# Extend the Strassen down-projection to half the columns of each MLP's first row block

A Trainium2 kernel in raw Bass, reviewed for correctness before it was run.

## The reference

~~~python
import jax, jax.numpy as jnp
from jax import lax
import numpy as np
D_MODEL = 1024
BATCH = 1
SEQ = 1024
DEPTH = 2
DEC_BATCH = 1
DEC_SEQ = 32
PAST_LEN = 256
CHUNK = 64
A_CHUNK = 128
D_A = D_MODEL // 2
A_HEADS = 4
A_HEAD_DIM = D_A // A_HEADS
D_B = D_MODEL // 2
B_HEADS = 8
B_HEAD_DIM = D_B // B_HEADS
B_CONV = 4
LRU_C = 8.0
D_C = D_MODEL
C_CONV = 3
D_FF = 4 * D_MODEL
N_EVEN = (DEPTH + 1) // 2
N_ODD = DEPTH // 2
D_IN_EVEN = 2 * D_A + 2 * D_B
EPS = 1e-6
kernel_name = "hybrid_gmlp_rglru_shortconv_stream_step"
def rmsnorm(x, g):
    xf = x.astype(jnp.float32)
    y = xf * lax.rsqrt(jnp.mean(xf * xf, axis=-1, keepdims=True) + EPS)
    return (y * g.astype(jnp.float32)).astype(x.dtype)
def causal_dwconv(x, buf, w):
    width = w.shape[0]
    T = x.shape[1]
    xf = jnp.concatenate([buf.astype(x.dtype), x], axis=1)
    y = w[0] * xf[:, 0:T]
    for k in range(1, width):
        y = y + w[k] * xf[:, k:k + T]
    return y, xf[:, -(width - 1):]
def spatial_gating(u, v, w_s, b_s):
    bsz, T, _ = v.shape
    L = min(T, A_CHUNK)
    n = T // L
    pos = jnp.arange(L)
    mask = (pos[None, :] // CHUNK) <= (pos[:, None] // CHUNK)
    w = jnp.where(mask[None], w_s[:, :L, :L], 0).astype(v.dtype)
    vc = v.reshape(bsz, n, L, A_HEADS, A_HEAD_DIM)
    s = jnp.einsum('hij,bnjhc->bnihc', w, vc) + b_s[:, :L].T[None, None, :, :, None].astype(v.dtype)
    return u * s.reshape(bsz, T, D_A)
def rg_lru(x, h0, wa, ba, wx, bx, lam):
    bsz, T, _ = x.shape
    xh = x.reshape(bsz, T, B_HEADS, B_HEAD_DIM)
    r = jax.nn.sigmoid((jnp.einsum('bthi,hij->bthj', xh, wa).reshape(bsz, T, D_B) + ba).astype(jnp.float32))
    ig = jax.nn.sigmoid((jnp.einsum('bthi,hij->bthj', xh, wx).reshape(bsz, T, D_B) + bx).astype(jnp.float32))
    log_a = -LRU_C * r * jax.nn.softplus(-lam.astype(jnp.float32))
    a = jnp.exp(log_a)
    bterm = jnp.sqrt(-jnp.expm1(2.0 * log_a)) * ig * x.astype(jnp.float32)
    def combine(p, q):
        a1, b1 = p
        a2, b2 = q
        return a1 * a2, a2 * b1 + b2
    a_cum, b_cum = lax.associative_scan(combine, (a, bterm), axis=1)
    h = b_cum + a_cum * h0.astype(jnp.float32)[:, None]
    return h.astype(x.dtype), h[:, -1].astype(x.dtype)
def mixer_even(h, conv_buf, h0, w_in, v_gain, w_s, b_s, conv_w, conv_b, wa, ba, wx, bx, lam, w_out):
    z = h @ w_in
    u, v, xb, gb = jnp.split(z, [D_A, 2 * D_A, 2 * D_A + D_B], axis=-1)
    u = jax.nn.gelu(u)
    v = rmsnorm(jax.nn.gelu(v), v_gain)
    a_out = spatial_gating(u, v, w_s, b_s)
    xc, new_buf = causal_dwconv(xb, conv_buf, conv_w)
    hr, h_last = rg_lru(xc + conv_b, h0, wa, ba, wx, bx, lam)
    b_out = hr * jax.nn.gelu(gb)
    out = jnp.concatenate([a_out, b_out], axis=-1) @ w_out
    return out, v, new_buf, h_last
def mixer_odd(h, conv_buf, w_in, conv_w, w_out):
    bg, cg, xv = jnp.split(h @ w_in, 3, axis=-1)
    y, new_buf = causal_dwconv(cg * xv, conv_buf, conv_w)
    return (bg * y) @ w_out, new_buf
def trunk(x, b_conv, b_h, c_conv, p):
    v_rows, b_conv_new, b_h_new, c_conv_new = [], [], [], []
    for l in range(DEPTH):
        hn = rmsnorm(x, p['norm_mix_pre'][l])
        if l % 2 == 0:
            e = l // 2
            m, v, bc, bh = mixer_even(hn, b_conv[e], b_h[e], p['w_in_even'][e], p['a_v_gain'][e],
                                      p['a_w_s'][e], p['a_b_s'][e], p['b_conv_w'][e], p['b_conv_b'][e],
                                      p['b_wa'][e], p['b_ba'][e], p['b_wx'][e], p['b_bx'][e],
                                      p['b_lambda'][e], p['w_out_even'][e])
            v_rows.append(v)
            b_conv_new.append(bc)
            b_h_new.append(bh)
        else:
            o = l // 2
            m, cc = mixer_odd(hn, c_conv[o], p['c_w_in'][o], p['c_conv_w'][o], p['c_w_out'][o])
            c_conv_new.append(cc)
        x = x + rmsnorm(m, p['norm_mix_post'][l])
        hn = rmsnorm(x, p['norm_ffn_pre'][l])
        f = jnp.square(jax.nn.relu(hn @ p['mlp_up'][l])) @ p['mlp_down'][l]
        x = x + rmsnorm(f, p['norm_ffn_post'][l])
    return x, jnp.stack(v_rows), jnp.stack(b_conv_new), jnp.stack(b_h_new), jnp.stack(c_conv_new)
def setup_inputs(seed: int = 0) -> dict:
    key = jax.random.key(seed)
    ks = jax.random.split(key, 32)
    nrm = lambda k, shape, s: jax.random.normal(k, shape, jnp.float32) * s
    gain = lambda k, shape: 1.0 + 0.05 * jax.random.normal(k, shape, jnp.float32)
    a_init = jax.random.uniform(ks[19], (N_EVEN, D_B), jnp.float32, 0.9, 0.999)
    return {
        'x_prompt': nrm(ks[0], (BATCH, SEQ, D_MODEL), 1.0),
        'x_sample': nrm(ks[1], (DEC_BATCH, DEC_SEQ, D_MODEL), 1.0),
        'cache_b_conv': nrm(ks[2], (N_EVEN, DEC_BATCH, B_CONV - 1, D_B), 1.0),
        'state_b_h': nrm(ks[3], (N_EVEN, DEC_BATCH, D_B), 0.5),
        'cache_c_conv': nrm(ks[4], (N_ODD, DEC_BATCH, C_CONV - 1, D_C), 1.0),
        'norm_mix_pre': gain(ks[5], (DEPTH, D_MODEL)),
        'norm_mix_post': gain(ks[6], (DEPTH, D_MODEL)),
        'norm_ffn_pre': gain(ks[7], (DEPTH, D_MODEL)),
        'norm_ffn_post': gain(ks[8], (DEPTH, D_MODEL)),
        'w_in_even': nrm(ks[9], (N_EVEN, D_MODEL, D_IN_EVEN), D_MODEL ** -0.5),
        'a_v_gain': gain(ks[10], (N_EVEN, D_A)),
        'a_w_s': nrm(ks[11], (N_EVEN, A_HEADS, A_CHUNK, A_CHUNK), A_CHUNK ** -0.5),
        'a_b_s': 1.0 + 0.1 * jax.random.normal(ks[12], (N_EVEN, A_HEADS, A_CHUNK), jnp.float32),
        'b_conv_w': nrm(ks[13], (N_EVEN, B_CONV, D_B), B_CONV ** -0.5),
        'b_conv_b': nrm(ks[14], (N_EVEN, D_B), 0.01),
        'b_wa': nrm(ks[15], (N_EVEN, B_HEADS, B_HEAD_DIM, B_HEAD_DIM), B_HEAD_DIM ** -0.5),
        'b_ba': nrm(ks[16], (N_EVEN, D_B), 0.1),
        'b_wx': nrm(ks[17], (N_EVEN, B_HEADS, B_HEAD_DIM, B_HEAD_DIM), B_HEAD_DIM ** -0.5),
        'b_bx': nrm(ks[18], (N_EVEN, D_B), 0.1),
        'b_lambda': jnp.log(a_init) - jnp.log1p(-a_init),
        'w_out_even': nrm(ks[20], (N_EVEN, D_A + D_B, D_MODEL), (D_A + D_B) ** -0.5),
        'c_w_in': nrm(ks[21], (N_ODD, D_MODEL, 3 * D_C), D_MODEL ** -0.5),
        'c_conv_w': nrm(ks[22], (N_ODD, C_CONV, D_C), C_CONV ** -0.5),
        'c_w_out': nrm(ks[23], (N_ODD, D_C, D_MODEL), D_C ** -0.5),
        'mlp_up': nrm(ks[24], (DEPTH, D_MODEL, D_FF), D_MODEL ** -0.5),
        'mlp_down': nrm(ks[25], (DEPTH, D_FF, D_MODEL), D_FF ** -0.5),
    }
def reference(x_prompt, x_sample, cache_b_conv, state_b_h, cache_c_conv,
              norm_mix_pre, norm_mix_post, norm_ffn_pre, norm_ffn_post,
              w_in_even, a_v_gain, a_w_s, a_b_s, b_conv_w, b_conv_b, b_wa, b_ba, b_wx, b_bx,
              b_lambda, w_out_even, c_w_in, c_conv_w, c_w_out, mlp_up, mlp_down):
    p = dict(norm_mix_pre=norm_mix_pre, norm_mix_post=norm_mix_post,
             norm_ffn_pre=norm_ffn_pre, norm_ffn_post=norm_ffn_post,
             w_in_even=w_in_even, a_v_gain=a_v_gain, a_w_s=a_w_s, a_b_s=a_b_s,
             b_conv_w=b_conv_w, b_conv_b=b_conv_b, b_wa=b_wa, b_ba=b_ba, b_wx=b_wx, b_bx=b_bx,
             b_lambda=b_lambda, w_out_even=w_out_even, c_w_in=c_w_in, c_conv_w=c_conv_w,
             c_w_out=c_w_out, mlp_up=mlp_up, mlp_down=mlp_down)
    dt = x_prompt.dtype
    zb = jnp.zeros((N_EVEN, BATCH, B_CONV - 1, D_B), dt)
    zh = jnp.zeros((N_EVEN, BATCH, D_B), dt)
    zc = jnp.zeros((N_ODD, BATCH, C_CONV - 1, D_C), dt)
    y_prompt, _, bconv_p, bh_p, cconv_p = trunk(x_prompt, zb, zh, zc, p)
    y_sample, v_s, bconv_s, bh_s, cconv_s = trunk(x_sample, cache_b_conv, state_b_h, cache_c_conv, p)
    return (y_prompt, y_sample, v_s, bconv_p, bh_p, cconv_p, bconv_s, bh_s, cconv_s)
_drawn_inputs = setup_inputs
def setup_inputs(seed=0):
    import zlib
    import numpy as np
    out = dict(_drawn_inputs(seed))
    spreads = {}
    factors = {}
    for name, (base, spread) in spreads.items():
        noise = np.random.default_rng([zlib.crc32(name.encode()), seed]).standard_normal(out[name].shape)
        drawn = base * np.exp(spread * noise) if base else spread * noise
        out[name] = __import__('jax').numpy.asarray(drawn.astype(out[name].dtype))
    for name, factor in factors.items():
        out[name] = (out[name] * factor).astype(out[name].dtype)
    return out
~~~

## The kernel before

This version passed the check below.

Parts that the change does not touch are left out, as marked.

~~~python
from collections import namedtuple
from contextlib import ExitStack
import concourse.bass as bass
from concourse import mybir
P = 128
D = 1024
SEQ = 1024
DEC = 32
TOK = SEQ + DEC
NT = 3
TT = TOK // NT
TS = TOK
XS = TOK
KC = D // P
FF = 4096
GROUPS = FF // D
HALF = D // 2
HC = HALF // P
EPS = 1e-6
CB = 4
CC = 3
QUAD = 32
NJ = TT // QUAD
NB = 6
HT = TOK // 2
QT = HT // 2
SC = 4
WS = 28 * P
FORMS = 7 * 2 * P
M0, M1 = 6, 7
V_GAIN, V_CONV_B, V_BIAS, V_LAMBDA, V_H0 = 0, 64, 80, 92, 96
V_CONV_C, V_VALUE, V_ROWS = 100, 124, 128
G_MIX_PRE, G_FFN_PRE, G_MIX_POST, G_FFN_POST = 0, 2, 4, 6
PRE_GAIN = [G_MIX_PRE, G_FFN_PRE, G_MIX_PRE + 1, G_FFN_PRE + 1]
POST_GAIN = [G_MIX_POST, G_FFN_POST, G_MIX_POST + 1, G_FFN_POST + 1]
T_CONV_B, T_H, T_CONV_C, T_COLS = 0, 24, 32, 64
LB = (CB - 1) + SEQ + (CB - 1) + DEC
LV = LB - (CB - 1)
LT = LV // 3
LS = SEQ + CB - 1
PB = (CC - 1) + SEQ + (CC - 1) + DEC
PS = SEQ + CC - 1
F32 = mybir.dt.float32
F32R = mybir.dt.float32r
ALU = mybir.AluOpType
ACT = mybir.ActivationFunctionType
# ... lines 47 to 49 left out
PRODUCT = {"s1": (A11, "B11", "A", 0, 0), "s2": (A12, "B21", "B", 0, 0), "s3": (S4, "B22", "C", 0, 1),
           "s4": (A22, "T4", "A", 1, 0), "s5": (S1, "T1", "C", 1, 1), "s6": (S2, "T2", "A", 0, 1),
           "s7": (S3, "T3", "A", 1, 1)}
CHAIN_START = ("s1", "s2", "s5")
PAIR_ORDER = ([("s1", 0), ("s5", 0), ("s1", 1), ("s2", 0), ("s6", 0), ("s3", 0), ("s7", 0), ("s5", 1), ("s4", 0),
               ("s6", 1), ("s2", 1), ("s7", 1), ("s3", 1), ("s4", 1)],
              [("s1", 0), ("s5", 0), ("s6", 0), ("s2", 0), ("s7", 0), ("s3", 0), ("s1", 1), ("s4", 0), ("s5", 1),
               ("s6", 1), ("s2", 1), ("s7", 1), ("s3", 1), ("s4", 1)])
EVEN_COLS = [8, 9, 10, 11, 4, 5, 6, 7, 12, 13, 14, 15, 0, 1, 2, 3]
EVEN_KINDS = ["xb"] * 4 + ["v"] * 4 + ["gb"] * 4 + ["u"] * 4
ROTATING = ("p0", "p1", "p2")
def plan():
    units, loads, starts, outs, ups, groups = [], [], [], [], [], []
    freed = {s: None for s in ROTATING}
    def oldest():
        return min(ROTATING, key=lambda s: -1 if freed[s] is None else freed[s])
    def load(name, row, col, slot, free, pair=False, duo=False):
        loads.append([name, row, col, slot, free, None, pair, duo])
        return len(loads) - 1
    def use(l, t, src, kind, m):
        if loads[l][5] is None:
            loads[l][5] = len(units)
        units.append(Unit(l, t, src, kind, m))
        if loads[l][3] in freed:
            freed[loads[l][3]] = len(units) - 1
    def panel(name, row, col, src, kind, m, slot=None, free=None):
        if slot is None:
            slot = oldest()
# ... lines 78 to 81 left out
    def tile_block(panels, src, slots):
# ... lines 83 to 89 left out
        for t in range(NT):
            for l, (name, row, col, kind, m) in zip(ls, panels):
                use(l, t, src, kind, m)
    def out_group(name, row, kind):
        x_done = len(units) - 1 if kind != "dn3" else ups[-1]
        outs.append(len(units))
# ... lines 96 to 103 left out
    def half_down(l):
# ... lines 105 to 113 left out
        tile_block([(("mlp_down", l), 3 * D, m, "dn3", m) for m in range(4, 8)], "H",
                   [(None, None)] * 3 + [("x", len(units) - 1)])
    def last_down(l, row):
        x_done = len(units) - 1
        outs.append(len(units))
# ... lines 119 to 122 left out
                free = freed[slot]
                freed[slot] = len(units) + 100
            else:
                slot, free = (("hc", groups[-1] + 27), ("x", x_done))[m // 2 - 2]
            ls.append(load(("mlp_down", l), row, m, slot, free, duo=True))
        for t in range(NT):
            for m in range(8):
                use(ls[m // 2], t, "H", "dn3", m)
    def strassen_down(l, row):
        groups.append(len(units))
        for h in range(1 if (l, row) == (0, 3 * D) else 2):
            pair = []
            for kind, p in PAIR_ORDER[h]:
                if p == len(pair):
                    slot = oldest()
                    pair.append(load(("mlp_down", l), row, 2 * (2 * h + p), slot, freed[slot], True))
                    freed[slot] = len(units) + 100
                use(pair[p], 0, "H", kind, 2 * h + p)
    def mlp(l):
        starts.append(len(units))
        tile_block([(("mlp_up", l), 0, m, "up", m) for m in range(4)], "X", entry())
        for m in range(0, 8, 2):
            slot = oldest()
            i = load(("mlp_down", l), 0, m, slot, freed[slot], duo=True)
            for h in range(2):
                for t in range(NT):
                    use(i, t, "H", "dn0", m + h)
        for g in range(1, 7 if l == 1 else 7):
            for j in range(SC):
                slot = oldest()
                i = load(("mlp_up", l), 0, SC * g + j, slot, freed[slot])
                for t in ((0, 1, 2) if j < 2 else (2, 1, 0)):
                    use(i, t, "X", "us", j)
            strassen_down(l, SC * g * P)
        if l == 0:
            for m in range(SC, KC):
                panel(("mlp_up", l), 0, 3 * KC + m, "X", "up", m)
# ... lines 160 to 176 left out
               "X", entry())
    panel(w, 0, 0, "X", "k0", 0)
    panel(w, 0, 1, "X", "k0", 1)
    for c in range(2, KC):
        panel(w, 0, KC + c, "X", "k1", c)
        panel(w, 0, 2 * KC + c, "X", "k2", c)
        panel(w, 0, c, "X", "k0", c)
    out_group(("c_w_out", 0), 0, "oo")
    mlp(1)
    return units, [Load(*l) for l in loads], starts, outs, groups
def up_pieces(u):
    if u.kind == "up":
        return [(0, TT, None, None)]
    if u.t == 1:
        return [(0, HT - TT, 0, TT), (HT - TT, TT, 1, 0)]
    return [(0, TT, 0, 0) if u.t == 0 else (0, TT, 1, 2 * TT - HT)]
def tile_pieces(t):
    lo, hi = t * TT, (t + 1) * TT
    if hi <= SEQ:
        return [(0, TT, lo, False)]
    return [(0, SEQ - lo, lo, False), (SEQ - lo, hi - SEQ, SEQ, True)]
def build(nc, A, O):
    UNITS, LOADS, START, OUT, GROUP = plan()
    N_UNITS, N_LOADS = len(UNITS), len(LOADS)
    SECOND = sum(g < START[2] for g in GROUP)
    DOWN = [UNITS[o + 1].m == 1 for o in OUT]
    PER_TILE = [8 if d else 4 for d in DOWN]
    BLOCK = [o if d else o + 12 for o, d in zip(OUT, DOWN)]
    def step(n, b, half=0):
        s = n - BLOCK[b]
        if DOWN[b] and s >= 24:
            return s - 12
        if DOWN[b]:
            return s // 2 if s % 2 == half else None
        return s
    high_at, low_at = [], []
    for l in LOADS[4:]:
        if l.pair:
            gs, p = max(g for g in GROUP if g <= l.first), l.col // 2
            high_at.append(gs + (-5, -3, 7, 12)[p])
            low_at.append([[gs - 4], [gs - 2], [gs + 8 + i for i in range(4)], [gs + 14 + i for i in range(4)]][p])
        elif l.slot == "x" and l.duo:
            high_at.append(l.free + 2)
            low_at.append([high_at[-1] + 1])
        elif l.slot in ("ha", "hb"):
            high_at.append(l.free + 1)
            low_at.append([high_at[-1] + 1])
# ... lines 224 to 227 left out
    SCALAR_OUT = ("eo", "oo")
    STRASSEN = tuple(PRODUCT)
# ... lines 230 to 232 left out
    R = []
# ... lines 234 to 270 left out
    with ExitStack() as ctx:
# ... lines 272 to 280 left out
        def sem(name):
            return ctx.enter_context(nc.semaphore(name))
        CH = KC * TOK
# ... lines 284 to 388 left out
        W = [w_views(l.slot, i) for i, l in enumerate(LOADS)]
# ... lines 390 to 394 left out
        SLOTS = ROTATING + ("s", "x", "ha", "hb", "hc")
        landed = [sum((64 if o.slot == "hc" else 32 if o.slot in ("ha", "hb") or o.pair or o.duo else 16) for o in LOADS[:i + 1] if o.slot == l.slot)
                  for i, l in enumerate(LOADS)]
        x_save = [nc.dram_tensor(f"x_save{u}", [P, CH], F32, kind="Internal").ap() for u in range(4)]
        ps = ctx.enter_context(nc.psum_tensor("ps", [P, 8, 512], F32))
        def bank(n):
            return ps[:, R[n] % NB, 0:TT]
        def sq_tmp(n):
            return tmp[R[n] % 3]
        def cols(buf, slot, c0, w):
            return buf[:, slot * TS + c0:slot * TS + c0 + w]
        def t_form(buf, i, c):
            return cols(buf, 3 + i, c * HT, HT)
        def b12_raw(c):
            return cols(h_hi_raw, c, HT, HT)
        def b11_raw(c):
            return cols(h_lo_raw, c, HT, HT)
        def moving(buf, form, c, q):
            slot, c0 = {"B11": (c, 0), "B21": (2 + c, 0), "B22": (2 + c, HT)}.get(form, (None, None))
            if slot is None:
                slot, c0 = 3 + int(form[1]), c * HT
            return cols(buf, slot, c0 + q * QT, QT)
        def square_place(u, half, c0, w):
            if u.m < 2:
                return cols((h_lo_raw, h_hi_raw)[half], u.m, HT + c0, w)
            return cols(h_lo_raw, (7, 6)[half], (u.m - 2) * HT + c0, w)
        def split_pieces(u):
            return [p for p in up_pieces(u) if not (u.m < 2 and p[2] == 1)]
        def pair_loads(q):
            return [i for i, l in enumerate(LOADS) if l.pair and GROUP.index(max(g for g in GROUP if g <= l.first)) == q]
        PAIRS = [pair_loads(q) for q in range(len(GROUP))]
        BY_POOL = [sum(4 * (len(p) - 1) for p in PAIRS[:q]) for q in range(len(GROUP))]
        def pair_sums(engine, eng, l, signal, before):
            w = W[l][2]
            a11, a12, a21, a22, s1, s2, s4 = [w[:, 2 * b:2 * b + 2, :] for b in (A11, A12, S3, A22, S1, S2, S4)]
            eng.wait_ge(w_in[LOADS[l].slot], landed[l])
            engine.tensor_tensor(s1, a21, a22, ALU.add).then_inc(signal, 1)
            eng.wait_ge(signal, before + 1)
            engine.tensor_tensor(a21, a11, a21, ALU.subtract).then_inc(signal, 1)
            engine.tensor_tensor(s2, s1, a11, ALU.subtract).then_inc(signal, 1)
            eng.wait_ge(signal, before + 3)
            engine.tensor_tensor(s4, a12, s2, ALU.subtract).then_inc(signal, 1)
        w_in = {s: sem(f"w_in_{s}") for s in SLOTS}
        w_high = sem("w_high")
# ... lines 439 to 457 left out
        w_half = sem("w_half")
        w_halves = sem("w_halves")
        w_low = sem("w_low")
        w_sum_p = sem("w_sum_p")
        w_sum_d = sem("w_sum_d")
        t_sum = sem("t_sum")
        t4_sum = sem("t4_sum")
        t_high = sem("t_high")
        t1_ready = sem("t1_ready")
        b12_raws = sem("b12_raws")
        b12_high = sem("b12_high")
        b12_ready = sem("b12_ready")
        t23_ready = sem("t23_ready")
        t4_ready = sem("t4_ready")
        soft_ok = sem("soft_ok")
        soft_act = sem("soft_act")
        col = sem("col")
        rooted = sem("rooted")
        inverted = sem("inverted")
# ... lines 477 to 531 left out
        NORM = {(-1, "pre", t): t for t in range(NT)}
# ... lines 533 to 536 left out
        COLS_STEP = {("post", 0): (4, 6), ("post", 1): (8, 6), ("pre", 0): (10, 5), ("post", 2): (13, 4),
                     ("pre", 1): (16, 3), ("pre", 2): (21, 6)}
        COL_AT = {}
# ... lines 540 to 547 left out
        OUT_LAST = [at + k * t + k - 1 for at, k in zip(BLOCK, PER_TILE) for t in range(NT)] + [b - 1 for b in BLOCK]
        FIRST_TWO = [s + i for s in START[1:] for i in range(2)]
        EARLY_LOW = [UNITS[s].load + i for s in START[1:] for i in (2, 3)]
        GATE_STEPS = (((10, 5), (11, 0), (11, 3), (11, 6), (12, 1), (12, 4)),
# ... lines 552 to 554 left out
        CONV_AT = (8, 10, 15, 21)
        DECAY_AT = (12, 17, 23, 31)
        SCAN_AT = (14, 18, 24, 32)
        STATE_AT = (18, 22, 28, 35)
        SPATIAL_FIRST = 30
        SPATIAL_BANK = [M1, M1] + [M0, M1] * 5
        GATE_AT = {at: (j, i) for j, steps in enumerate(GATE_STEPS) for i, at in enumerate(steps)}
        VALUE_AT = {(16 + 3 * c + (i + 1) // 2, ((5, 1, 5), (5, 3, 7))[c % 2][i]): (c, i)
                    for c in range(HC) for i in range(3)}
        SPATIAL_AT = {(SPATIAL_FIRST + i, 3): i for i in range(3 * HC)}
        SMALL_AT = set(GATE_AT) | set(VALUE_AT)
        MIX = [4, 5, 6, 7, 0, 1, 2, 3]
        TMP_NO = {n: i for i, n in enumerate(n for n, u in enumerate(UNITS) if u.kind in ("k2", "k0"))}
        UNIT_OF = {(u.kind, u.m, u.t): n for n, u in enumerate(UNITS) if u.kind in ("k1", "k2", "k0")}
        LAST_COLS = 3 * QUAD
# ... lines 570 to 677 left out
        def _(pool):
# ... lines 679 to 709 left out
            for i, d in enumerate(range(QUAD - P, P, QUAD)):
                pool.wait_ge(quad_ok, i + 1)
                nc.gpsimd.affine_select(out=quads[:, :], in_=quads[:, :], compare_op=ALU.not_equal, fill=1.0, base=d,
                                        pattern=[[-1, P]], channel_multiplier=1).then_inc(quad_ok, 1)
            softplus()
            pool.wait_ge(ws_in, 16)
            nc.gpsimd.memset(ws_t[64:P, :, 0:64], 0.0).then_inc(ws_masked, 1)
            pool.wait_ge(ws_masked, 1)
            def t1_low(q, c):
                pool.wait_ge(t_high, 8 * q + c + 1)
                raw = t_form(h_lo_raw, 1, c)
                nc.gpsimd.tensor_tensor(t_form(h_lo, 1, c), raw, t_form(h_hi, 1, c).bitcast(F32), ALU.subtract
                                        ).then_inc(t1_ready, 1)
            def t4_add(q, c):
                pool.wait_ge(h_ready, index[GROUP[q] - (4, 1)[c]] + 1)
                pool.wait_ge(t_sum, 4 * q + 2 * c + 2)
                raw = t_form(h_lo_raw, 4, c)
                nc.gpsimd.tensor_tensor(raw, raw, t_form(h_lo_raw, 2, c), ALU.subtract).then_inc(t4_sum, 1)
            def t4_low(q, c):
                pool.wait_ge(t_high, 8 * q + (5, 8)[c])
                raw = t_form(h_lo_raw, 4, c)
                nc.gpsimd.tensor_tensor(t_form(h_lo, 4, c), raw, t_form(h_hi, 4, c).bitcast(F32), ALU.subtract
                                        ).then_inc(t4_ready, 1)
            def strassen_group(q):
                t1_low(q, 0)
                t1_low(q, 1)
                pair_sums(nc.gpsimd, pool, PAIRS[q][0], w_sum_p, BY_POOL[q])
                for c in range(2):
                    t4_add(q, c)
                    t4_low(q, c)
                for i, l in enumerate(PAIRS[q][2:]):
                    pair_sums(nc.gpsimd, pool, l, w_sum_p, BY_POOL[q] + 4 * i + 4)
            for q in range(SECOND):
                strassen_group(q)
            pool.wait_ge(pe_unit, START[2])
            for c in range(2):
                nc.gpsimd.memset(cp[c][:, 0:CC - 1], 0.0).then_inc(czeros, 1)
            for n in TMP_NO:
                u = UNITS[n]
                c, t = u.m, u.t
                if u.kind == "k2":
                    if (c, t) == (2, 0):
                        pool.wait_ge(x_saved, 48 * 2)
                        pool.wait_ge(x_ready, 24 * 3)
                        for i in (2, 3):
                            nc.gpsimd.memset(cp[i][:, 0:CC - 1], 0.0).then_inc(czeros, 1)
                    if c >= 4 and t == 0:
                        pool.wait_ge(cconv, 6 * (c - 1))
                        pool.wait_ge(ctails, 2 * (c - 1))
                    pool.wait_ge(evac_d, evac_no[UNIT_OF["k1", c, t]] + 1)
                    pool.wait_ge(evac_d, evac_no[n] + 1)
                    for (o0, w, tok, smp) in tile_pieces(t):
                        dst = (PS + CC - 1) if smp else (CC - 1 + tok)
                        ins = nc.gpsimd.tensor_tensor(chunk_buf(cp, c)[:, dst:dst + w], sq_tmp(n)[:, o0:o0 + w],
                                                      chunk_buf(cg, c)[:, tok:tok + w], ALU.mult)
                    ins.then_inc(y_mul, 1)
                else:
                    y = chunk_buf(cy, c)[:, t * TT:(t + 1) * TT]
                    pool.wait_ge(cconv, 6 * c + 6)
                    pool.wait_ge(evac_d, evac_no[n] + 1)
                    nc.gpsimd.tensor_tensor(y, sq_tmp(n)[:, :], y, ALU.mult).then_inc(y_mul, 1)
                    pool.wait_ge(y_mul, TMP_NO[n] + 1)
                    pool.wait_ge(y_high, 3 * c + t + 1)
                    nc.gpsimd.tensor_tensor(pt(h_lo, c, t), y, pt(h_hi, c, t).bitcast(F32),
                                            ALU.subtract).then_inc(y_ready, 1)
            for q in range(SECOND, len(GROUP)):
                strassen_group(q)
            pool.wait_ge(inverted, NORM[3, "post", 2] + 1)
            for b in range(4):
                nc.gpsimd.tensor_copy(last_rstd[b * QUAD:(b + 1) * QUAD, :],
                                      rcol[b * QUAD:(b + 1) * QUAD, 3 + b::4]).then_inc(last_r, 1)
        @block.tensor
        def _(pe):
            EVEN_ORDER = (4, 5, 6, 7, 0, 1, 2, 3)
            IN_ORDER = tuple(range(KC))
            def unit(n):
                u = UNITS[n]
                X = u.src == "X"
# ... lines 788 to 801 left out
                for i, k in enumerate(order):
# ... lines 803 to 811 left out
                    if i == len(order) - 1:
                        last.then_inc(pe_unit, 1)
                    between(n, i)
            def bank_free(n):
                o = bank_user[n]
                if o is not None:
                    pe.wait_ge(evac_a if UNITS[o].kind in SCALAR_OUT else evac_d, evac_no[o] + 1)
            def form_ready(n, q, form):
                gs = GROUP[q]
                if form == "B11":
                    pe.wait_ge(h_ready, index[gs - 7] + 1)
                if form in ("B21", "B22"):
                    pe.wait_ge(h_ready, index[gs - 1] + 1)
                if form == "T1":
                    pe.wait_ge(t1_ready, 2 * q + 2)
                if form == "T2":
                    pe.wait_ge(t23_ready, 4 * q + 3)
                if form == "T3":
                    pe.wait_ge(t23_ready, 4 * q + 4)
                if form == "T4":
                    pe.wait_ge(t4_ready, 2 * q + 2)
            def product(n):
                u = UNITS[n]
                a, form, chain = PRODUCT[u.kind][0:3]
                q = GROUP.index(max(g for g in GROUP if g <= n))
                pe.wait_ge(w_ready, u.load + 1)
                if u.m == 0:
                    form_ready(n, q, form)
                if chain == "A" and u.m == 1 and u.kind == "s1" and q in (0, SECOND):
                    phase = START.index(max(s for s in START if s <= n))
                    pe.wait_ge(rooted, NORM[phase - 1, "pre", 2] + 1)
                    pe.wait_ge(sgu_ok, 3 * HC)
                bank_free(n)
                for i, b in enumerate(banks(n)):
                    dst = ps[:, b, 0:QT]
                    for c in range(2):
                        wh, wl = [W[u.load][which][:, 2 * a + c, :] for which in range(2)]
                        hi, lo = moving(h_hi, form, c, i), moving(h_lo, form, c, i)
# ... lines 850 to 852 left out
                        last = nc.tensor.matmul(dst, wl, hi, start=False, stop=(c == 1), skip_group_check=True)
                last.then_inc(pe_unit, 1)
            def first_high(n, h):
                if h == 1:
# ... lines 857 to 989 left out
            last = N_UNITS - 1
            pe.wait_ge(evac_d, evac_no[last - 4] + 1)
            old_rows(0, 0)
            pe.wait_ge(evac_d, evac_no[last - 2] + 1)
            old_rows(1, 2)
            n = NORM[3, "post", 2]
# ... lines 996 to 998 left out
            pe.wait_ge(folded, n + 2)
            nc.tensor.matmul(ps[:, M0, 0:NJ], quads[:, :], fold[(n + 1) % 6], start=False, stop=True).then_inc(col, 1)
            pe.wait_ge(evac_d, evac_no[last] + 1)
            out_rows(0, LAST_BANK[0])
            pe.wait_ge(old_ok, 1)
            out_rows(1, LAST_BANK[1])
        @block.scalar
        def _(act):
            def high(l):
                if LOADS[l].pair:
                    q = GROUP.index(max(g for g in GROUP if g <= LOADS[l].first))
                    p = LOADS[l].col // 2
                    if p == 1:
                        act.wait_ge(w_sum_d, 4 * q + 4)
                    else:
                        act.wait_ge(w_sum_p, BY_POOL[q] + (4, None, 8, 12)[p])
                act.wait_ge(w_in[LOADS[l].slot], landed[l])
                nc.scalar.copy(W[l][0], W[l][2]).then_inc(w_high, 1)
            def rs_root(b, what, t):
                n = NORM[b, what, t]
                act.wait_ge(col, n + 1)
                wait(act, inverted, n)
                nc.scalar.activation(root, ps[:, M0, 0:NJ], ACT.Sqrt, bias=eps[:, 0:1],
                                     scale=1.0 / D).then_inc(rooted, 1)
            def x_squares(u, t):
                for h in range(2):
                    if u > 0:
                        act.wait_ge(x_new, 6 * (u - 1) + 2 * t + h + 1)
                        if t == 2:
                            act.wait_ge(pe_unit, START[u])
                        dst = part((x_old, x_old, h_hi_raw)[t], 4 * h, 4 * h + 4, t)
                    else:
# ... lines 1031 to 1042 left out
            def out_unit(n):
# ... lines 1044 to 1057 left out
                else:
                    if u.kind == "eo":
                        act.wait_ge(mix_mul, 24)
                        act.wait_ge(v_out, 16)
                    wait(act, x_saved, 48 * b)
                    act.wait_ge(pe_unit, n + 1)
                    nc.scalar.activation(sq_tmp(n)[:, :], bank(n), ACT.Square).then_inc(f_sq, 1)
                    nc.scalar.activation(pt(f, u.m, u.t), bank(n), ACT.Identity,
                                         scale=gain(POST_GAIN[b], u.m)).then_inc(evac_a, 1)
            def up_unit(n):
                u = UNITS[n]
                act.wait_ge(evac_d, evac_no[n] + 1)
                nc.scalar.activation(sq_tmp(n)[:, :], sq_tmp(n)[:, :], ACT.Square).then_inc(h_sq, 1)
                act.wait_ge(h_sq, sq_no[n] + 1)
                nc.scalar.copy(pt(h_hi, u.m, u.t), sq_tmp(n)[:, :]).then_inc(h_high, 1)
            def up_halves(n):
                u = UNITS[n]
                act.wait_ge(evac_d, evac_no[n] + 1)
                split = split_pieces(u)
                for o0, o1, half, c0 in up_pieces(u):
                    nc.scalar.activation(square_place(u, half, c0, o1 - o0), sq_tmp(n)[:, o0:o1], ACT.Square
                                         ).then_inc(h_sq if split else h_high, 1)
                if not split:
                    return
                act.wait_ge(h_sq, sq_no[n] + len(up_pieces(u)))
                for o0, o1, half, c0 in split:
                    last = nc.scalar.copy(cols(h_hi, u.m, half * HT + c0, o1 - o0), square_place(u, half, c0, o1 - o0))
                last.then_inc(h_high, 1)
            def b12_split():
                act.wait_ge(t_sum, 4 * SECOND)
                act.wait_ge(t_high, 8 * (SECOND - 1) + 8)
                for c in range(2):
                    nc.scalar.copy(cols(h_lo_raw, c, HT, HT), b12_raw(c)).then_inc(b12_raws, 1)
                for c in range(2):
                    act.wait_ge(b12_raws, c + 1)
                    nc.scalar.copy(cols(h_hi, c, HT, HT), cols(h_lo_raw, c, HT, HT)).then_inc(b12_high, 1)
            def t_cast(i, c):
                nc.scalar.copy(t_form(h_hi, i, c), t_form(h_lo_raw, i, c)).then_inc(t_high, 1)
            def t_casts(n):
                for q, gs in enumerate(GROUP):
                    s = n - gs
                    if s in (-9, -6):
                        c = (-9, -6).index(s)
                        act.wait_ge(h_ready, index[gs - (10, 7)[c]] + 1)
                        t_cast(1, c)
                    if s in (-5, -1):
# ... lines 1104 to 1247 left out
            GELU_AT = {14: 0, 17: 1, 20: 2, 23: 3, 26: 4, 31: 5, 33: 6, 35: 7, 38: 8, 41: 9, 44: 10}
            MIX_AT = {30: 0, 33: 1, 35: 2, 37: 3, 43: 4, 44: 5, 46: 6}
# ... lines 1250 to 1283 left out
            def odd_tail(c):
                b = chunk_buf(cp, c)
                act.wait_ge(y_mul, TMP_NO[UNIT_OF["k2", c, 2]] + 1)
                nc.scalar.copy(tail_c[:, 0, :, c:c + 1], b[:, SEQ:SEQ + CC - 1].unsqueeze(2)).then_inc(ctails, 1)
                nc.scalar.copy(tail_c[:, 1, :, c:c + 1], b[:, PB - (CC - 1):PB].unsqueeze(2)).then_inc(ctails, 1)
            def odd_unit(n):
                u = UNITS[n]
# ... lines 1291 to 1295 left out
                if u.kind == "k0":
                    act.wait_ge(y_mul, TMP_NO[n] + 1)
                    nc.scalar.copy(pt(h_hi, c, u.t), chunk_buf(cy, c)[:, u.t * TT:(u.t + 1) * TT]).then_inc(y_high, 1)
            for n in range(N_UNITS):
                if n == OUT[0]:
# ... lines 1301 to 1307 left out
                if kind == "us":
                    up_halves(n)
                if n + 3 in GROUP:
                    t_casts(n)
                if kind in ("k1", "k2", "k0"):
                    odd_unit(n)
                if kind in ("eo", "oo", "dn3"):
                    out_unit(n)
                turn_after(n)
                if n == GROUP[SECOND - 1] + 6:
                    b12_split()
                for l in range(4, N_LOADS):
                    if high_at[l - 4] == n:
                        high(l)
                if n + 3 not in GROUP:
                    t_casts(n)
            def old_copy(i, a):
                c0, rows = last_rows(i)
                act.wait_ge(old_pe, i + 1)
                nc.scalar.copy(rows, ps[:, a:a + 2, :].rearrange("p b (k n) -> p (b k) n", k=4)).then_inc(old_ok, 1)
            rs_root(3, "post", 2)
            old_copy(0, 0)
# ... lines 1330 to 1332 left out
        def _(dve):
            def low(l):
                dve.wait_ge(w_high, l + 1)
                hi, lo, raw = W[l]
                nc.vector.tensor_tensor(lo, raw, hi.bitcast(F32), ALU.subtract).then_inc(w_ready, 1)
            def low_part(l, i, parts):
                dve.wait_ge(w_high, l + 1)
# ... lines 1340 to 1398 left out
            def out_sum(n):
# ... lines 1400 to 1404 left out
                else:
                    wait(dve, f_acc, i)
                    nc.vector.tensor_tensor(dst, dst, sq, ALU.add).then_inc(f_acc, 1)
            def h_low(n):
                u = UNITS[n]
                dve.wait_ge(h_high, index[n] + 1)
                nc.vector.tensor_tensor(pt(h_lo, u.m, u.t), sq_tmp(n)[:, :], pt(h_hi, u.m, u.t).bitcast(F32),
                                        ALU.subtract).then_inc(h_ready, 1)
            def halves_low(n):
                u = UNITS[n]
# ... lines 1415 to 1419 left out
                if u.m < 2 and u.t == 2:
                    last = nc.vector.tensor_tensor(t_form(h_lo_raw, 1, u.m), b12_raw(u.m), b11_raw(u.m), ALU.subtract)
                last.then_inc(h_ready, 1)
            def t3_add(q, c):
                t3 = t_form(h_lo_raw, 3, c)
                dve.wait_ge(h_ready, index[GROUP[q] - (5, 2)[c]] + 1)
                nc.vector.tensor_tensor(t3, t3, b12_raw(c), ALU.subtract).then_inc(t_sum, 1)
            def t2_add(q, c):
                dve.wait_ge(t_sum, 4 * q + 2 * c + 1)
                nc.vector.tensor_tensor(t_form(h_lo_raw, 2, c), t_form(h_lo_raw, 3, c), b11_raw(c), ALU.add
                                        ).then_inc(t_sum, 1)
            def t_low(q, i, c):
                dve.wait_ge(t_high, 8 * q + {3: (3, 6), 2: (4, 7)}[i][c])
                if i == 2:
                    dve.wait_ge(t4_sum, 2 * q + c + 1)
                nc.vector.tensor_tensor(t_form(h_lo, i, c), t_form(h_lo_raw, i, c), t_form(h_hi, i, c).bitcast(F32),
                                        ALU.subtract).then_inc(t23_ready, 1)
            def b12_low():
                for c in range(2):
                    dve.wait_ge(b12_high, c + 1)
                    nc.vector.tensor_tensor(cols(h_lo, c, HT, HT), cols(h_lo_raw, c, HT, HT),
                                            cols(h_hi, c, HT, HT).bitcast(F32), ALU.subtract).then_inc(b12_ready, 1)
            def strassen_before(n):
                if UNITS[n - 1].kind == "us" and n + 1 not in GROUP:
                    halves_low(n - 1)
                for q, gs in enumerate(GROUP):
                    if n == gs - 4:
# ... lines 1447 to 1471 left out
            def evacuate(n):
                u, i = UNITS[n], index[n]
                t, m = u.t, u.m
                dve.wait_ge(pe_unit, n + 1)
                if u.kind in ("up", "us"):
                    scale = factors(n)
                    if i % 96 < 3:
                        dve.wait_ge(f_acc, 24 * (START.index(max(s for s in START if s <= n))))
                    else:
                        dve.wait_ge(h_ready, i - 2)
                    ins = nc.vector.scalar_tensor_tensor(sq_tmp(n)[:, :], bank(n), 0.0, scale, ALU.max, ALU.mult)
                if u.kind == "dn0":
                    dve.wait_ge(x_saved, 48 if n < START[2] else 144)
                    ins = nc.vector.tensor_copy(pt(f, m, t), bank(n))
                if u.kind in STRASSEN:
                    a, fm, c0, c1 = banks(n)[0], *f_blocks(n)
                    dve.wait_ge(evac_d, evac_no[f_writer[n]] + 1)
                    sums = f[:, fm * TOK + c0:fm * TOK + c1].rearrange("p (q n) -> p q n", q=2)
                    ins = nc.vector.tensor_tensor(sums, ps[:, a:a + 2, 0:QT], sums, ALU.add)
                if u.kind == "dn3":
                    dve.wait_ge(evac_d, evac_no[f_writer[n]] + 1)
                    ins = nc.vector.tensor_tensor(pt(f, m, t), bank(n), pt(f, m, t), ALU.add)
                if u.kind == "xb":
                    scale = factors(n)
                    dve.wait_ge(zeros, 1)
                    for (o0, w, tok, smp) in tile_pieces(t):
                        dst = LS + CB - 1 if smp else CB - 1 + tok
                        ins = nc.vector.tensor_tensor(xb_pad[:, m, dst:dst + w], ps[:, R[n] % NB, o0:o0 + w],
# ... lines 1500 to 1511 left out
                if u.kind == "k1":
                    if m >= 4:
                        dve.wait_ge(y_mul, TMP_NO[UNIT_OF["k2", m - 2, 2]] + 1)
                    if m in (2, 3):
                        dve.wait_ge(x_saved, 48 * 2)
                        dve.wait_ge(x_ready, 24 * 3)
                    ins = nc.vector.tensor_tensor(chunk_buf(cg, m)[:, t * TT:(t + 1) * TT], bank(n), factors(n), ALU.mult)
# ... lines 1519 to 1642 left out
            MUL_AT = {28: 0, 32: 1, 34: 2, 36: 3, 39: 4, 42: 5, 45: 6}
            MIX_LOW_AT = {35: 0, 36: 1, 37: 2, 39: 3, 44: 4, 45: 5, 47: 6}
# ... lines 1645 to 1743 left out
            for n in range(N_UNITS):
# ... lines 1745 to 1768 left out
                        rs_fold(b, "post", t)
                if UNITS[n - 1].kind == "up" and n - 1 not in FIRST_TWO:
                    h_low(n - 1)
                for l in range(4, N_LOADS):
                    if low_at[l - 4][0] - (l == 4) == n < OUT[0]:
                        low(l)
                if n < OUT[0]:
                    even_unit(n)
                turn_after(n)
                if n == START[2] + 11:
                    odd_convolve(0)
                if n == START[2] + 13:
                    odd_convolve(1)
                if kind == "k0" and UNITS[n].t == 0 and UNITS[n].m >= 2:
                    odd_convolve(UNITS[n].m)
                for l in range(4, N_LOADS):
                    if n < OUT[0] or l in EARLY_LOW or n not in low_at[l - 4]:
                        continue
                    if LOADS[l].pair:
# ... lines 1788 to 1791 left out
            dve.wait_ge(f_sq, 96)
            dve.wait_ge(col, n - 4)
            nc.vector.tensor_reduce(fold[(n + 1) % 6], sq_tmp(N_UNITS - 1)[:, :].rearrange("p (j c) -> p j c", c=QUAD),
                                    mybir.AxisListType.X, ALU.add, apply_transpose=True).then_inc(folded, 1)
            dve.wait_ge(rooted, n + 1)
            nc.vector.reciprocal(rcol, root).then_inc(inverted, 1)
# ... lines 1798 to 1805 left out
            dve.wait_ge(f_scaled, 18 + 5)
            nc.vector.tensor_tensor(c, c, part(x_old, 0, KC, 2, 0, LAST_COLS), ALU.add).then_inc(x_new, 1)
            dve.wait_ge(last_r, 4)
            for i in range(2):
# ... lines 1810 to 1817 left out
VEC_SRC = ["norm_mix_pre", "norm_ffn_pre", "norm_mix_post", "norm_ffn_post", "b_conv_w", "b_conv_b", "b_ba", "b_bx",
           "b_lambda", "state_b_h", "c_conv_w", "a_v_gain", "cache_b_conv", "cache_c_conv"]
CACHE_ROWS = (CB - 1) * HC + (CC - 1) * KC
SOFT_STEPS = 5 + 12 + 6
LAST_BANK = (4, 0)
_INS = ['a_v_gain', 'a_b_s', 'b_wa', 'b_wx', 'w_out_even', 'c_w_in', 'c_w_out', 'mlp_up', 'mlp_down']
_OUTS = [("y_cols", (2, P, KC, TT)), ("y_last", (P, KC, 3 * QUAD)), ("y_rows", (2, P, D)), ("v", (1, 1, DEC, HALF)),
         ("states", (P, T_COLS))]
def kernel(**inputs):
# ... lines 1827 to 1842 left out
    for name in laid:
        a = _np.ascontiguousarray(laid[name])
        arrays[f"in_{name}_dram"] = a
        ins[name] = nc.dram_tensor(f"in_{name}_dram", a.shape, _mybir.dt.from_np(a.dtype), kind="ExternalInput").ap()
    for name, shape in _OUTS:
        outs[name] = nc.dram_tensor(f"out_{name}_dram", shape, _mybir.dt.float32, kind="ExternalOutput").ap()
# ... lines 1849 to 1861 left out
~~~

## The change

Each MLP's first 512 hidden rows used 24 plain `dn0` products. Now only output chunks 0–3 stay plain, and chunks 4–7 use the second half of the seven-product Strassen–Winograd schedule. The first block's hidden values exist only as high and low parts, so DVE rebuilds T1–T4 from those parts into slots 4–7 of the H buffers, ACT casts them, and Pool and DVE form the low parts. The first product to reach an output block copies it into `f`, and later ones add. The goal is less TensorE work per MLP.

~~~diff
--- before.py
+++ after.py
@@ -58,9 +58,9 @@
 EVEN_COLS = [8, 9, 10, 11, 4, 5, 6, 7, 12, 13, 14, 15, 0, 1, 2, 3]
 EVEN_KINDS = ["xb"] * 4 + ["v"] * 4 + ["gb"] * 4 + ["u"] * 4
 ROTATING = ("p0", "p1", "p2")
 def plan():
-    units, loads, starts, outs, ups, groups = [], [], [], [], [], []
+    units, loads, starts, outs, ups, groups, early = [], [], [], [], [], [], []
     freed = {s: None for s in ROTATING}
     def oldest():
         return min(ROTATING, key=lambda s: -1 if freed[s] is None else freed[s])
     def load(name, row, col, slot, free, pair=False, duo=False):
@@ -128,10 +128,10 @@
         for t in range(NT):
             for m in range(8):
                 use(ls[m // 2], t, "H", "dn3", m)
     def strassen_down(l, row):
-        groups.append(len(units))
-        for h in range(1 if (l, row) == (0, 3 * D) else 2):
+        (groups if row else early).append(len(units))
+        for h in {0: (1,), 3 * D: (0,) if l == 0 else (0, 1)}.get(row, (0, 1)):
             pair = []
             for kind, p in PAIR_ORDER[h]:
                 if p == len(pair):
                     slot = oldest()
@@ -140,14 +140,15 @@
                 use(pair[p], 0, "H", kind, 2 * h + p)
     def mlp(l):
         starts.append(len(units))
         tile_block([(("mlp_up", l), 0, m, "up", m) for m in range(4)], "X", entry())
-        for m in range(0, 8, 2):
+        for m in range(0, SC, 2):
             slot = oldest()
             i = load(("mlp_down", l), 0, m, slot, freed[slot], duo=True)
             for h in range(2):
                 for t in range(NT):
                     use(i, t, "H", "dn0", m + h)
+        strassen_down(l, 0)
         for g in range(1, 7 if l == 1 else 7):
             for j in range(SC):
                 slot = oldest()
                 i = load(("mlp_up", l), 0, SC * g + j, slot, freed[slot])
@@ -182,9 +183,9 @@
         panel(w, 0, 2 * KC + c, "X", "k2", c)
         panel(w, 0, c, "X", "k0", c)
     out_group(("c_w_out", 0), 0, "oo")
     mlp(1)
-    return units, [Load(*l) for l in loads], starts, outs, groups
+    return units, [Load(*l) for l in loads], starts, outs, groups, early
 def up_pieces(u):
     if u.kind == "up":
         return [(0, TT, None, None)]
     if u.t == 1:
@@ -195,9 +196,9 @@
     if hi <= SEQ:
         return [(0, TT, lo, False)]
     return [(0, SEQ - lo, lo, False), (SEQ - lo, hi - SEQ, SEQ, True)]
 def build(nc, A, O):
-    UNITS, LOADS, START, OUT, GROUP = plan()
+    UNITS, LOADS, START, OUT, GROUP, EARLY = plan()
     N_UNITS, N_LOADS = len(UNITS), len(LOADS)
     SECOND = sum(g < START[2] for g in GROUP)
     DOWN = [UNITS[o + 1].m == 1 for o in OUT]
     PER_TILE = [8 if d else 4 for d in DOWN]
@@ -210,9 +211,13 @@
             return s // 2 if s % 2 == half else None
         return s
     high_at, low_at = [], []
     for l in LOADS[4:]:
-        if l.pair:
+        if l.pair and l.row == 0:
+            e = max(g for g in EARLY if g <= l.first)
+            high_at.append(e + (-7, -1)[l.col // 2 - 2])
+            low_at.append([high_at[-1] + 1 + i for i in range(4)])
+        elif l.pair:
             gs, p = max(g for g in GROUP if g <= l.first), l.col // 2
             high_at.append(gs + (-5, -3, 7, 12)[p])
             low_at.append([[gs - 4], [gs - 2], [gs + 8 + i for i in range(4)], [gs + 14 + i for i in range(4)]][p])
         elif l.slot == "x" and l.duo:
@@ -420,11 +425,16 @@
             return cols(h_lo_raw, (7, 6)[half], (u.m - 2) * HT + c0, w)
         def split_pieces(u):
             return [p for p in up_pieces(u) if not (u.m < 2 and p[2] == 1)]
         def pair_loads(q):
-            return [i for i, l in enumerate(LOADS) if l.pair and GROUP.index(max(g for g in GROUP if g <= l.first)) == q]
+            return [i for i, l in enumerate(LOADS) if l.pair and l.row > 0 and GROUP.index(max(g for g in GROUP if g <= l.first)) == q]
         PAIRS = [pair_loads(q) for q in range(len(GROUP))]
         BY_POOL = [sum(4 * (len(p) - 1) for p in PAIRS[:q]) for q in range(len(GROUP))]
+        EARLY_PAIRS = [[i for i, l in enumerate(LOADS) if l.pair and g <= l.first < g + 14] for g in EARLY]
+        def block_of(buf, row, half):
+            return tiles3(buf)[:, 2 * row:2 * row + 2, half * HT:(half + 1) * HT]
+        def sums_of(buf, i):
+            return cols(buf, 3 + i, 0, TS).rearrange("p (c n) -> p c n", c=2)
         def pair_sums(engine, eng, l, signal, before):
             w = W[l][2]
             a11, a12, a21, a22, s1, s2, s4 = [w[:, 2 * b:2 * b + 2, :] for b in (A11, A12, S3, A22, S1, S2, S4)]
             eng.wait_ge(w_in[LOADS[l].slot], landed[l])
@@ -463,8 +473,13 @@
         t_sum = sem("t_sum")
         t4_sum = sem("t4_sum")
         t_high = sem("t_high")
         t1_ready = sem("t1_ready")
+        w_sum_e = sem("w_sum_e")
+        e_sum = sem("e_sum")
+        e_high = sem("e_high")
+        e_low_p = sem("e_low_p")
+        e_low_d = sem("e_low_d")
         b12_raws = sem("b12_raws")
         b12_high = sem("b12_high")
         b12_ready = sem("b12_ready")
         t23_ready = sem("t23_ready")
@@ -738,8 +753,17 @@
                     t4_add(q, c)
                     t4_low(q, c)
                 for i, l in enumerate(PAIRS[q][2:]):
                     pair_sums(nc.gpsimd, pool, l, w_sum_p, BY_POOL[q] + 4 * i + 4)
+            def early_group(e):
+                pair_sums(nc.gpsimd, pool, EARLY_PAIRS[e][0], w_sum_e, 8 * e)
+                for i, high in ((1, 1), (4, 4)):
+                    pool.wait_ge(e_high, 4 * e + high)
+                    nc.gpsimd.tensor_tensor(sums_of(h_lo, i), sums_of(h_lo_raw, i), sums_of(h_hi, i).bitcast(F32),
+                                            ALU.subtract).then_inc(e_low_p, 1)
+                    if i == 1:
+                        pair_sums(nc.gpsimd, pool, EARLY_PAIRS[e][1], w_sum_e, 8 * e + 4)
+            early_group(0)
             for q in range(SECOND):
                 strassen_group(q)
             pool.wait_ge(pe_unit, START[2])
             for c in range(2):
@@ -771,8 +795,9 @@
                     pool.wait_ge(y_mul, TMP_NO[n] + 1)
                     pool.wait_ge(y_high, 3 * c + t + 1)
                     nc.gpsimd.tensor_tensor(pt(h_lo, c, t), y, pt(h_hi, c, t).bitcast(F32),
                                             ALU.subtract).then_inc(y_ready, 1)
+            early_group(1)
             for q in range(SECOND, len(GROUP)):
                 strassen_group(q)
             pool.wait_ge(inverted, NORM[3, "post", 2] + 1)
             for b in range(4):
@@ -829,16 +854,23 @@
                 if form == "T3":
                     pe.wait_ge(t23_ready, 4 * q + 4)
                 if form == "T4":
                     pe.wait_ge(t4_ready, 2 * q + 2)
+            def early_ready(e, form):
+                if form in ("T1", "T4"):
+                    pe.wait_ge(e_low_p, 2 * e + (1 if form == "T1" else 2))
+                if form in ("T3", "T2"):
+                    pe.wait_ge(e_low_d, 2 * e + (1 if form == "T3" else 2))
             def product(n):
                 u = UNITS[n]
                 a, form, chain = PRODUCT[u.kind][0:3]
-                q = GROUP.index(max(g for g in GROUP if g <= n))
+                early = LOADS[u.load].row == 0
                 pe.wait_ge(w_ready, u.load + 1)
+                if early and u.m == 2:
+                    early_ready(sum(g <= n for g in EARLY) - 1, form)
                 if u.m == 0:
-                    form_ready(n, q, form)
-                if chain == "A" and u.m == 1 and u.kind == "s1" and q in (0, SECOND):
+                    form_ready(n, GROUP.index(max(g for g in GROUP if g <= n)), form)
+                if early and u.m == 3 and u.kind == "s1":
                     phase = START.index(max(s for s in START if s <= n))
                     pe.wait_ge(rooted, NORM[phase - 1, "pre", 2] + 1)
                     pe.wait_ge(sgu_ok, 3 * HC)
                 bank_free(n)
@@ -1004,9 +1036,12 @@
             out_rows(1, LAST_BANK[1])
         @block.scalar
         def _(act):
             def high(l):
-                if LOADS[l].pair:
+                if LOADS[l].pair and LOADS[l].row == 0:
+                    e = sum(g <= LOADS[l].first for g in EARLY) - 1
+                    act.wait_ge(w_sum_e, 8 * e + (4, 8)[LOADS[l].col // 2 - 2])
+                elif LOADS[l].pair:
                     q = GROUP.index(max(g for g in GROUP if g <= LOADS[l].first))
                     p = LOADS[l].col // 2
                     if p == 1:
                         act.wait_ge(w_sum_d, 4 * q + 4)
@@ -1082,8 +1117,14 @@
                 act.wait_ge(h_sq, sq_no[n] + len(up_pieces(u)))
                 for o0, o1, half, c0 in split:
                     last = nc.scalar.copy(cols(h_hi, u.m, half * HT + c0, o1 - o0), square_place(u, half, c0, o1 - o0))
                 last.then_inc(h_high, 1)
+            def early_casts(n):
+                for e, g in enumerate(EARLY):
+                    for at, i, done in ((-10, 1, 3), (-7, 3, 6), (-5, 2, 8), (-3, 4, 10)):
+                        if n == g + at:
+                            act.wait_ge(e_sum, 10 * e + done)
+                            nc.scalar.copy(sums_of(h_hi, i), sums_of(h_lo_raw, i)).then_inc(e_high, 1)
             def b12_split():
                 act.wait_ge(t_sum, 4 * SECOND)
                 act.wait_ge(t_high, 8 * (SECOND - 1) + 8)
                 for c in range(2):
@@ -1313,8 +1354,9 @@
                     odd_unit(n)
                 if kind in ("eo", "oo", "dn3"):
                     out_unit(n)
                 turn_after(n)
+                early_casts(n)
                 if n == GROUP[SECOND - 1] + 6:
                     b12_split()
                 for l in range(4, N_LOADS):
                     if high_at[l - 4] == n:
@@ -1433,8 +1475,36 @@
                 if i == 2:
                     dve.wait_ge(t4_sum, 2 * q + c + 1)
                 nc.vector.tensor_tensor(t_form(h_lo, i, c), t_form(h_lo_raw, i, c), t_form(h_hi, i, c).bitcast(F32),
                                         ALU.subtract).then_inc(t23_ready, 1)
+            def early_sums(n):
+                for e, g in enumerate(EARLY):
+                    if not -12 <= n - g < 0:
+                        continue
+                    t1, t2, t3, t4 = [sums_of(h_lo_raw, i) for i in (1, 2, 3, 4)]
+                    b11, b12, b21, b22 = [[block_of(buf, row, half) for buf in (h_hi_raw, h_lo_raw)]
+                                          for row in range(2) for half in range(2)]
+                    steps = {-12: [(t1, b12[0], b11[0], ALU.subtract), (t1, t1, b12[1], ALU.add)],
+                             -11: [(t1, t1, b11[1], ALU.subtract)],
+                             -10: [(t3, b22[0], b12[0], ALU.subtract)],
+                             -9: [(t3, t3, b22[1], ALU.add)],
+                             -8: [(t3, t3, b12[1], ALU.subtract)],
+                             -7: [(t2, t3, b11[0], ALU.add)],
+                             -6: [(t2, t2, b11[1], ALU.add)],
+                             -5: [(t4, b21[0], t2, ALU.subtract)],
+                             -4: [(t4, t4, b21[1], ALU.add)]}
+                    order = [at for at in sorted(steps) for _ in steps[at]]
+                    if n == g - 12:
+                        dve.wait_ge(pe_unit, g - 12 - 2)
+                        dve.wait_ge(h_ready, index[g - 13] + 1)
+                    for i, (out, a, b, op) in enumerate(steps.get(n - g, [])):
+                        dve.wait_ge(e_sum, 10 * e + order.index(n - g) + i)
+                        nc.vector.tensor_tensor(out, a, b, op).then_inc(e_sum, 1)
+                    for at, i, high in ((-5, 3, 2), (-3, 2, 3)):
+                        if n == g + at:
+                            dve.wait_ge(e_high, 4 * e + high)
+                            nc.vector.tensor_tensor(sums_of(h_lo, i), sums_of(h_lo_raw, i),
+                                                    sums_of(h_hi, i).bitcast(F32), ALU.subtract).then_inc(e_low_d, 1)
             def b12_low():
                 for c in range(2):
                     dve.wait_ge(b12_high, c + 1)
                     nc.vector.tensor_tensor(cols(h_lo, c, HT, HT), cols(h_lo_raw, c, HT, HT),
@@ -1484,11 +1554,15 @@
                     dve.wait_ge(x_saved, 48 if n < START[2] else 144)
                     ins = nc.vector.tensor_copy(pt(f, m, t), bank(n))
                 if u.kind in STRASSEN:
                     a, fm, c0, c1 = banks(n)[0], *f_blocks(n)
-                    dve.wait_ge(evac_d, evac_no[f_writer[n]] + 1)
                     sums = f[:, fm * TOK + c0:fm * TOK + c1].rearrange("p (q n) -> p q n", q=2)
-                    ins = nc.vector.tensor_tensor(sums, ps[:, a:a + 2, 0:QT], sums, ALU.add)
+                    if f_writer[n] is None:
+                        dve.wait_ge(x_saved, 48 if n < START[2] else 144)
+                        ins = nc.vector.tensor_copy(sums, ps[:, a:a + 2, 0:QT])
+                    else:
+                        dve.wait_ge(evac_d, evac_no[f_writer[n]] + 1)
+                        ins = nc.vector.tensor_tensor(sums, ps[:, a:a + 2, 0:QT], sums, ALU.add)
                 if u.kind == "dn3":
                     dve.wait_ge(evac_d, evac_no[f_writer[n]] + 1)
                     ins = nc.vector.tensor_tensor(pt(f, m, t), bank(n), pt(f, m, t), ALU.add)
                 if u.kind == "xb":
@@ -1774,8 +1848,9 @@
                         low(l)
                 if n < OUT[0]:
                     even_unit(n)
                 turn_after(n)
+                early_sums(n)
                 if n == START[2] + 11:
                     odd_convolve(0)
                 if n == START[2] + 13:
                     odd_convolve(1)
~~~

## The check

The check is the build for the chip, then a run in the instruction-level simulator with its race detector on. The run must end, and the outputs must be finite and agree with the reference within bounds. The ways it can end:

A. it passes
B. a data race: two accesses to the same memory (SBUF, PSUM or DRAM) that nothing orders, a PSUM bank conflict among them
C. a semaphore race: a wait that different increments can meet, or an increment or clear that is not ordered with a wait and can change what the wait sees
D. deadlock or hang: instructions wait on each other for ever, whether the build finds the cycle, the simulator stops, or the run times out
E. NaN or inf turns up in an output or on the way
F. wrong values: finite, but they differ from the reference by more than the check allows
G. a read of memory that was never written or still holds another tile's data, or an access out of bounds
H. the build refuses the kernel: no space, an operand or instruction that the hardware rules do not allow, or a check of the builder such as low-precision accumulation
I. the chip stops the program with an error

## The review, before the run

**Plan.** With s = START of an MLP, the units are 12 `up`, 12 `dn0`, then 14 products from e = s+24. Loads take columns 4 and 6, and `u.m` is 2 and 3. `{0: (1,), 3 * D: ...}` leaves the other rows as before. The rotating slots end freed at e-1, e+7 and e+13. A full group's second half leaves the same pattern, so the following `us` loads see what they already see between groups.

**Load order.** `w_high` and `w_ready` count loads in index order. The early pair has highs at e-7 and e-1, and lows at e-6..e-3 and e..e+3. The second `dn0` load is first used at e-6. Existing `us` loads must precede a pair whose high is at gs-5 and low at gs-4. That implies a lead of at least two units for highs and one for lows, so order holds. First uses are at e and e+6.

**Algebra.** The code forms T1=B12−B11, T3=B22−B12, T2=T3+B11 and T4=B21−T2. These match the signs in `t3_add`, `t2_add` and `t4_add`. `block_of` matches the `moving` blocks.

**`e_sum`, `e_high`.** Ten DVE steps run per group. T1 ends at 3, T3 at 6, T2 at 8 and T4 at 10, exactly the `done` values in `early_casts`. Casts go in order 1, 3, 2, 4. Pool waits for 1 and 4, and DVE for 2 and 3. The first `wait_ge(e_sum, 0)` is trivially met.

**In-place lows.** `h_lo` overlays `h_lo_raw`, so a low overwrites its raw sum.
- T3's low at e-5 follows T2's read of T3 at e-7, ordered by the `e_sum` waits at e-6 and e-5.
- T2's low at e-3 follows T4's read at e-5, ordered by the wait for 9 at e-4.
- Each low waits for its cast.

**Slots 4–7 of H.** The preceding output group read them. `dve.wait_ge(pe_unit, g - 12 - 2)` is past START. The tile-2 squares in `h_hi_raw` are consumed before the last `up` unit can be scaled. The sums start only after `h_ready` for g-13, that last `up` unit. The next `us` writes wait for `evac_d`, hence for PE to finish every early product.

**PE waits.** T1/T4 wait on `e_low_p` 1/2, and T3/T2 on `e_low_d` 1/2. The `u.m == 3` products follow the matching `u.m == 2` ones. B11, B21 and B22 were already waited for by the `dn0` units.

**Deadlock.** ACT at e-1 needs `w_sum_e` 8. That needs Pool past T1's low, plus a load whose slot is free after unit e-7. Neither depends on later ACT work. Pool runs `early_group(0)` and `early_group(1)` in phase order. Each `pair_sums` adds four, matching bases 8e and 8e+4.

**PSUM.** Chain A of the odd pair appears to be first to take M0/M1. The `rooted` and `sgu_ok` waits move with it to `u.m == 3`, at s+30. The last "pre" column sum is at step 21, s+9. The closing code hard-codes banks 0, 2 and 4 for the last six units. Plain counts are multiples of 12. With eleven second halves and twelve first halves, those numbers fit only if a second half advances the ring by a multiple of six, barring alignment code. Adding two more should therefore not move the end. The Trainium skill's PSUM page says `first_mm` clears a whole bank. Open chains sit in separate banks, as before.

**Numerics.** High plus low recovers nearly all of fp32, so the error should resemble the existing groups'.

**Least trusted place.** `if f_writer[n] is None` depends on bookkeeping not shown. It must give None for the first writers of chunks 4–7 in both MLPs. If the table were not reset per phase, the second MLP would add to stale `f`. If it took a maximum without a default, the build would fail. For a proper per-phase table, s1, s5, s6 and s4 copy, while s2, s7 and s3 add. The `x_saved` branch covers both MLPs, so None is clearly expected twice. `tiles3` and `banks` are likewise not shown.

Chances: A 0.75, B 0.05, C 0.02, D 0.04, E 0.01, F 0.07, G 0.01, H 0.04, I 0.01.

Forecast: A

## The result

The version read memory that it had not written, or went out of bounds.

~~~text
RuntimeError: Attempt to read data for sbuf tensor h_hi_raw_71 (id: 28) accessed memory that's potentially conflicting with
  - h_hi_51 (line 285, 
~~~

## The repair

A later version passed the same check. Against the failing version:

~~~diff
--- before.py
+++ after.py
@@ -1475,19 +1475,19 @@
                 if i == 2:
                     dve.wait_ge(t4_sum, 2 * q + c + 1)
                 nc.vector.tensor_tensor(t_form(h_lo, i, c), t_form(h_lo_raw, i, c), t_form(h_hi, i, c).bitcast(F32),
                                         ALU.subtract).then_inc(t23_ready, 1)
             def early_sums(n):
                 for e, g in enumerate(EARLY):
                     if not -12 <= n - g < 0:
                         continue
                     t1, t2, t3, t4 = [sums_of(h_lo_raw, i) for i in (1, 2, 3, 4)]
-                    b11, b12, b21, b22 = [[block_of(buf, row, half) for buf in (h_hi_raw, h_lo_raw)]
+                    b11, b12, b21, b22 = [[block_of(h_hi, row, half).bitcast(F32), block_of(h_lo, row, half).bitcast(F32)]
                                           for row in range(2) for half in range(2)]
                     steps = {-12: [(t1, b12[0], b11[0], ALU.subtract), (t1, t1, b12[1], ALU.add)],
                              -11: [(t1, t1, b11[1], ALU.subtract)],
                              -10: [(t3, b22[0], b12[0], ALU.subtract)],
                              -9: [(t3, t3, b22[1], ALU.add)],
                              -8: [(t3, t3, b12[1], ALU.subtract)],
                              -7: [(t2, t3, b11[0], ALU.add)],
                              -6: [(t2, t2, b11[1], ALU.add)],
                              -5: [(t4, b21[0], t2, ALU.subtract)],
~~~

## Why

**The fault.** The new DVE sums read slots 0 to 3 of the hidden buffers under names that did not write them. The failing line in `early_sums` is:

`b11, b12, b21, b22 = [[block_of(buf, row, half) for buf in (h_hi_raw, h_lo_raw)]`

The first MLP block is made of `up` units. Their high part is written by ACT in `up_unit` through `nc.scalar.copy(pt(h_hi, u.m, u.t), sq_tmp(n)[:, :])`. Their low part is written by DVE in `h_low`, whose destination is `pt(h_lo, u.m, u.t)`. In the code shown, nothing writes the first block's hidden values through `h_hi_raw` or `h_lo_raw`; the unsplit square stays in `sq_tmp`.

`h_hi` and `h_hi_raw` are separate tensors on shared memory. The tool says so by naming one as conflicting with the other. `b12_split` agrees: it moves `b12_raw(c)` out to `h_lo_raw` before writing `h_hi`.

**Order of events.** With `e = s + 24`, the step at `n == g - 12` falls on unit s+12. By then `dve.wait_ge(h_ready, index[g - 13] + 1)` has waited for the last `up` unit, so the bytes belong to `h_hi` and `h_lo`. The first instruction is `(t1, b12[0], b11[0], ALU.subtract)`. Element 0 of each block is the `h_hi_raw` view, so both inputs are read through `h_hi_raw`. The simulator refuses a read of bytes that another tensor now holds, which matches "Attempt to read data for sbuf tensor h_hi_raw_71" and the conflict with `h_hi_51`.

The older groups read `h_hi_raw` lawfully. Their `us` units put B12 squares there through `square_place`, and `b12_raw` reads them back under the same name.

**The repair.** It changes only the line quoted above, to `[block_of(h_hi, row, half).bitcast(F32), block_of(h_lo, row, half).bitcast(F32)]`. Each block is now read through the tensor that wrote it. The bitcast gives the fp32 view, as the kernel already does in `pt(h_hi, u.m, u.t).bitcast(F32)`.

The low half of the line is needed as well. The second step reads `b12[1]`, which was `h_lo_raw` over bytes written through `h_lo`, and would presumably be refused next (not run).

`sums_of(h_lo_raw, i)` rightly stays raw, because T1 to T4 are written under that name and read before their low parts replace them. The semaphores, the schedule in `steps`, the copy on `f_writer[n] is None` and the PE waits are untouched, and the later version passed with them.

No wait and no arithmetic changes. If the two names cover the same bytes at the same offsets, the repair reads the same bytes as before. It then satisfies the ownership rule without correcting any data.

**Not settled.** The tool text is cut off and names no reading line. The allocation of these tensors, around "line 285", is not printed, so an exact offset match between the names is inferred. Which of the two early groups stopped the run is not printed either; the first is reached first.

## On a chip

Probably only the checker objects: the SBUF page of the Trainium skill describes an engine operand as a start address with steps and counts, so a tensor's name does not reach the chip, and the reads are ordered after the writes by `h_ready`. This assumes that `h_hi_raw` and `h_hi` share offsets exactly, which the code suggests but does not print; if they did not, the sums would take wrong bytes.

## The review in hindsight

The step that fell short is "`block_of` matches the `moving` blocks." As a match of slots and columns it holds, but it went no further. PE calls `moving(h_hi, form, c, i)` and `moving(h_lo, form, c, i)`, while `early_sums` passes `(h_hi_raw, h_lo_raw)`: the same place under other names.

The review knew of the aliasing, since it wrote "`h_lo` overlays `h_lo_raw`". It used that only for slots 4–7, where the sums are written raw and read raw. For slots 0–3 it assumed that an ordered write was enough and did not ask under which name the write was made. `up_unit` and `h_low` answer that with `pt(h_hi, ...)` and `pt(h_lo, ...)`. The kernel's habit, in the older code shown, of `.bitcast(F32)` where a high part is read as fp32 was a further sign that the raw name is not a free synonym.

The review gave case G 0.01. Its least trusted place, `f_writer[n] is None`, was left as it was by the repair, and the later version passed.

## What to carry to other kernels

When two tensors share the same SBUF bytes, list for each read the name under which those bytes were last written; the simulator refuses most reads through the other name, even when a semaphore orders the two. Check this whenever new code reuses a buffer filled by a different producer path, since a raw view that is accepted after one path can be refused after another. To read the same bytes as another dtype, bitcast the view that wrote them.
